# A change to a kernel

A Trainium2 kernel in raw Bass. Each change is traced through the code before it is run; then its result is given, and at the end why.

## The inputs

From the reference program:

~~~python
D_MODEL = 1024
BATCH = 1
SEQ = 1024
DEPTH = 1
DEC_BATCH = 1
DEC_SEQ = 256
PAST_LEN = 128
D_MIX = D_MODEL
HY_WIDTH = D_MIX // 2
HY_STREAMS = 3
SHORT_CONV = 3
FILT_BANDS = 16
FILT_EMB = 1 + 2 * FILT_BANDS
FILT_HIDDEN = 64
DECAY_TARGET = 1e-2
FAST_DECAY_PCT = 0.3
SLOW_DECAY_PCT = 1.5
N_HEADS = 8
QK_NOPE = 64
QK_ROPE = 32
QK_DIM = QK_NOPE + QK_ROPE
V_DIM = 64
MLA_WIDTH = N_HEADS * V_DIM
Q_LORA = 256
KV_LORA = 128
ROPE_THETA = 10000.0
Q_BLOCK = 128
D_FF = 4 * D_MODEL
PLE_DIM = 256
EPS = 1e-6
IN_COLS = HY_STREAMS * HY_WIDTH + Q_LORA + KV_LORA + QK_ROPE
kernel_name = "hymba_hyena_mla_encoder"
F32 = jnp.float32
~~~

The reference program's inputs, by name, type and shape:

~~~text
x_prompt: float32 [1, 1024, 1024]
x_sample: float32 [1, 256, 1024]
p_prompt: float32 [1, 1, 1024, 256]
p_sample: float32 [1, 1, 256, 256]
attn_norm_w: float32 [1, 1024]
w_in: float32 [1, 1024, 1952]
conv_w: float32 [1, 3, 1536]
conv_b: float32 [1, 1536]
filt_w1: float32 [1, 33, 64]
filt_b1: float32 [1, 64]
filt_freq: float32 [1, 64]
filt_w2: float32 [1, 64, 64]
filt_b2: float32 [1, 64]
filt_w3: float32 [1, 64, 1024]
filt_bias: float32 [1, 512]
q_a_norm_w: float32 [1, 256]
w_q_b: float32 [1, 256, 768]
kv_a_norm_w: float32 [1, 128]
w_kv_b: float32 [1, 128, 1024]
q_norm_w: float32 [1, 96]
k_norm_w: float32 [1, 96]
hy_out_norm_w: float32 [1, 512]
mla_out_norm_w: float32 [1, 512]
w_out: float32 [1, 1024, 1024]
mlp_norm_w: float32 [1, 1024]
w_mlp1: float32 [1, 1024, 4096]
w_mlp2: float32 [1, 4096, 1024]
w_ple_gate: float32 [1, 1024, 1024]
w_ple_proj: float32 [1, 256, 1024]
ple_norm_w: float32 [1, 1024]
~~~

## The kernel

This version passes the check below. Parts that the changes do not touch are left out, as marked.

~~~python
import math
from contextlib import ExitStack
import numpy as np
import concourse.bass as bass
from concourse import mybir
F32 = mybir.dt.float32
F32R = mybir.dt.float32r
ALU = mybir.AluOpType
ACT = mybir.ActivationFunctionType
AX = mybir.AxisListType
P = 128
D = 1024
LP, LS = 1024, 256
T = LP + LS
KD = D // P
# ... lines 16 to 20 left out
TOKENS = [(0, 512), (512, 512), (1024, 256)]
TZ = T + 1
# ... lines 23 to 38 left out
B_GATE = B_PLE + 2
B_END = B_GATE + 8
J_IN = 0
J_ATT = J_IN + 16
# ... lines 43 to 52 left out
COUNT = {kc: n + 1 for n, kc in enumerate(sum((list(t) for t in LOWS), []))}
# ... lines 54 to 71 left out
    def settle(self, but=0):
# ... lines 73 to 77 left out
        self.before, self.per = self.start + self.count, per
# ... lines 79 to 82 left out
def build(nc, A, OUT):
    with ExitStack() as ctx:
# ... lines 85 to 93 left out
        PRM, LSUM, NMAX, CON, RING = 0, 384, 704, 736, 1760
# ... lines 95 to 108 left out
        ones, ident = con[:, 0:P], con[:, P:2 * P]
        wst = [at(f"wst{s}", 1024, RING + 4096 * s) for s in range(2)]
        wh = [at(f"wh{s}", 1024, RING + 4096 * (2 + s), F32R) for s in range(2)]
        wl = [at(f"wl{s}", 1024, RING + 4096 * (4 + s), F32R) for s in range(2)]
# ... lines 113 to 117 left out
        msx, epsx, eps2x, epsq, rxi, kvv, kvf = [
            at(n, 10, SMALL + 384 + 64 * k)
            for k, n in enumerate(["msx", "epsx", "eps2x", "epsq", "rxi", "kvv", "kvf"])]
# ... lines 121 to 123 left out
        XH = at("XH", KD * T, R1, F32R)
        XL = at("XL", KD * T, R1 + KD * TB, F32R)
# ... lines 126 to 130 left out
        xt = [at(f"xt{n}", D, o) for n, o in enumerate(
# ... lines 132 to 145 left out
        x1c = cv[:, T + TZ + 2:T + 2 * TZ + 2]
# ... lines 147 to 168 left out
        ctab, kroped, tabq = [at(n, T, R3 + k * TB) for k, n in enumerate(["ctab", "kroped", "tabq"])]
# ... lines 170 to 183 left out
        qh, ql, kh, kl = [[at(f"{n}{s}", T, R1 + (8 + 4 * s + k) * TB, F32R) for s in range(2)]
                          for k, n in enumerate(["qh", "ql", "kh", "kl"])]
        qsq0 = x1c[:, 0:T]
# ... lines 187 to 191 left out
        hyh = [at(f"hyh{k}", T, o, F32R) for k, o in enumerate([R3 + 2 * TB, R3, R3 + TB, R2])]
# ... lines 193 to 200 left out
        dsq, dss, drc, dt = [at(n, T, R3 + k * TB) for k, n in enumerate(["dsq", "dss", "drc", "dt"])]
        X = at("X", KD * T, R4)
        xhl = at("xhl", 8 * T, R2, F32R)
        xh = [tok(xhl, k) for k in range(4)] + [tok(XH, k) for k in range(4)]
        xl = [tok(xhl, 4 + k) for k in range(4)] + [tok(XL, k) for k in range(4)]
# ... lines 206 to 211 left out
        def raw(name, h=None):
            t = tiles[name][0]
            return t[:, :] if h is None else t[:, h * HALF:(h + 1) * HALF]
# ... lines 215 to 220 left out
        def slot(i):
# ... lines 222 to 250 left out
        def sub(t, k):
            return t[:, k * P:(k + 1) * P]
        def spare(j):
            s = j % 2 * 3 * BANK + T
            return ps[:, s:s + 10]
# ... lines 256 to 292 left out
        pq_mm, c_sq, c_f, c_hi, c_lo = [sem(n) for n in ("pq_mm", "c_sq", "c_f", "c_hi", "c_lo")]
# ... lines 294 to 364 left out
        def conv_out(i):
            c, u = part(i)
            return zc[:, c * TZ:(c + 1) * TZ] if u == 1 else x1c[:, :]
        def spectrum_ready(g):
            return 1 if g in (1, 9) else 2 if g in (0, 5, 3, 7) else 3
        def kb(n, m=None):
            return K[:, n * BANK:(n + 1 if m is None else m) * BANK]
# ... lines 372 to 405 left out
        def _(sp):
            def load_block(b, slot):
                sp.dma_start(wst[slot][:, :], A["wb"][b if b < B_MLP else b - NPROD]).then_inc(w_loaded[slot], 16)
            def load_next(b, slot):
                sp.wait_ge(w_lo, b - 1)
                load_block(b, slot)
# ... lines 412 to 423 left out
            def load_key_scale(j):
                if j >= 3:
                    sp.wait_ge(c_f, 6 * j - 6)
                elif j == 1:
                    sp.wait_ge(acc_free, J_IN + 16)
# ... lines 429 to 496 left out
            sp.wait_ge(acc_free, J_IN + 10)
            sp.dma_start(A["lat"][0][64:P], x1c[64:P, 0:T]).then_inc(latr_out, 16)
# ... lines 499 to 501 left out
            sp.dma_start(x1c[:, 0:T], A["kvd"].broadcast_to([P, T])).then_inc(kvb_in, 16)
# ... lines 503 to 506 left out
            sp.dma_start(A["lk"][0], x1c[:, 0:T]).then_inc(lat_out, 16)
# ... lines 508 to 510 left out
            sp.wait_ge(acc_free, J_IN + 11)
# ... lines 512 to 518 left out
            sp.wait_ge(acc_free, J_IN + 12)
# ... lines 520 to 709 left out
            for c, (o, n) in enumerate(TOKENS):
# ... lines 711 to 714 left out
        def _(act):
            fn = nc.scalar.activation
            def split(b, free=None):
                act.wait_ge(w_loaded[b % 2], 16 * ((b if b < B_MLP else b - NPROD) // 2 + 1))
                if free is not None:
                    act.wait_ge(*free)
                fn(wh[b % 2][:, :], wst[b % 2][:, :], ACT.Copy).then_inc(w_hi, 1)
            def split_att(b, free=None):
                act.wait_ge(w_loaded[b % 2], 16 * (b // 2 + 1))
                if free is not None:
# ... lines 725 to 741 left out
            def middle_tap(i):
                act.wait_ge(acc_free, J_IN + i + 1)
# ... lines 744 to 765 left out
            def split_at(i):
                split(B_IN + i, (mm_done, J_IN + i - 1))
# ... lines 768 to 807 left out
            act.wait_ge(mm_done, J_IN + 9)
            act.wait_ge(z_mul, CT)
            fn(x1c[:, 0:T], acc(J_IN + 8), ACT.Square).then_inc(kv_sq, 1)
            act.wait_ge(conv_done, 8)
            act.wait_ge(acc_free, J_IN + 8)
            fn(hraw[:, 0:T], acc(J_IN + 8), ACT.Identity, scale=par("kv_a")).then_inc(acc_free, 1)
            split_at(10)
            act.wait_ge(kv_var, 1)
            fn(x1c[0:64, 0:T], acc(J_IN + 9)[64:P, :], ACT.Copy).then_inc(kr_half, 1)
# ... lines 817 to 822 left out
            fn(x1c[:, 0:T].bitcast(F32R), hraw[:, 0:T], ACT.Copy).then_inc(lat_hi, 1)
            split_at(12)
            def query_latent(k):
                act.wait_ge(mm_done, J_IN + 11 + k)
                if k == 0:
                    act.wait_ge(lat_out, 32)
                else:
                    fn(kvv[:, :], spare(J_IN + 11), ACT.Copy).then_inc(lq_ev, 1)
                fn(x1c[:, 0:T], acc(J_IN + 10 + k), ACT.Square).then_inc(lq_sq, 1)
                if k:
                    act.wait_ge(lq_out, 16)
                act.wait_ge(acc_free, J_IN + 10 + k)
                fn(hraw[:, 0:T], acc(J_IN + 10 + k), ACT.Identity, scale=par("q_a", k)).then_inc(acc_free, 1)
# ... lines 836 to 852 left out
            def key_part(q):
                pair, i = q // 3, q % 3
                o, n = TOKENS[i]
# ... lines 856 to 886 left out
            split_att(B_ATT, (mm_done, J_IN + 15))
# ... lines 888 to 911 left out
            def operand_hi(j, i, key):
                o, n, _, _ = CHUNK[i]
                step = operand_step(j, i, key)
                act.wait_ge(c_f, step + 1)
                if step == 0:
                    act.wait_ge(kp_mm, 9)
                if j >= 2 and step == 6 * j:
                    act.wait_ge(s_mm, TURNS * (j - 1))
                dst = (kh if key else qh)[j % 2]
                fn(dst[:, o:o + n], cfc[step % 2][:, 0:n], ACT.Copy).then_inc(c_hi, 1)
# ... lines 922 to 988 left out
            for n in range(TURNS * NH):
# ... lines 990 to 1005 left out
                if h in (0, 2, 4) and t == 6:
                    split_att(B_ATT + 1 + h, (v_mm, 3 * (h // 2) + 3) if h else (mm_done, J_IN + 16))
# ... lines 1008 to 1042 left out
            def x_part(k):
                fn(xh[k], tok(X, k), ACT.Copy).then_inc(n_hi, 1)
# ... lines 1045 to 1100 left out
            def first_product_out(n):
# ... lines 1102 to 1106 left out
                fn(two(raw(parts[n % 2][0], 0)), slot(7 * n), ACT.Copy).then_inc(p1_read, 1)
# ... lines 1108 to 1161 left out
            for i in range(1, 112):
# ... lines 1163 to 1173 left out
                if i in (13, 14):
                    for at_, tile in enumerate(((parts[i - 13][1], 1), (parts[i - 13][0], 0), (parts[i - 13][1], 0),
# ... lines 1176 to 1192 left out
            for i in range(112):
# ... lines 1194 to 1202 left out
                if i == 106:
# ... lines 1204 to 1206 left out
                    for k in range(2):
                        fn(xh[6 + k], pst[k][:, :], ACT.Copy).then_inc(h_hi, 1)
# ... lines 1209 to 1226 left out
            for m in range(KD):
# ... lines 1228 to 1238 left out
                else:
                    for c, (o, n) in enumerate(TOKENS):
# ... lines 1241 to 1245 left out
        def _(pool):
# ... lines 1247 to 1252 left out
            def operand_lo(j, i, key):
                o, n, _, _ = CHUNK[i]
                step = operand_step(j, i, key)
                pool.wait_ge(c_hi, step + 1)
                hi, lo = (kh, kl) if key else (qh, ql)
                G.tensor_tensor(lo[j % 2][:, o:o + n], cfc[step % 2][:, 0:n], hi[j % 2][:, o:o + n].bitcast(F32),
# ... lines 1259 to 1394 left out
        def _(dve):
            V = nc.vector
            st = Steps(dve, dve_step)
            def split(b, slot):
                dve.wait_ge(w_hi, b + 1)
                V.tensor_tensor(wl[slot][:, :], wst[slot][:, :], wh[slot][:, :].bitcast(F32),
                                ALU.subtract).then_inc(w_lo, 1)
            def split_att(b):
                dve.wait_ge(w_hi, b + 1)
                V.tensor_tensor(wl[b % 2][:, 0:BANK], wst[b % 2][:, 0:BANK], wh[b % 2][:, 0:BANK].bitcast(F32),
                                ALU.subtract).then_inc(w_lo, 1)
            def diagonal(d, col=0):
                st.settle()
                st.link(V.reciprocal(rinv[:, col:col + 10], root[:, col:col + 10]))
                for t in range(10):
                    scale(sub(d, t), ident, rinv[:, col + t:col + t + 1])
# ... lines 1411 to 1439 left out
            def gate_z(c):
                dve.wait_ge(conv_done, 2 * c + 2)
                z = zc[:, c * TZ:(c + 1) * TZ]
                V.tensor_tensor(z, z, x1c[:, :], ALU.mult).then_inc(z_mul, 1)
# ... lines 1444 to 1459 left out
            def normed(i):
                dve.wait_ge(mm_done, J_IN + i + 1)
                if i:
                    dve.wait_ge(conv_done, conv_at(i))
                if i == 12:
                    dve.wait_ge(acc_free, J_IN + 12)
                for c, o, n in SEG:
                    tt(hraw[:, 1 + c:1 + c + n], acc(J_IN + i)[:, o:o + n], rx[:, o:o + n], ALU.mult)
# ... lines 1468 to 1481 left out
            def t_(t, n, m=None):
                return t[:, n * BANK:(n + 1 if m is None else m) * BANK]
# ... lines 1484 to 1662 left out
            dve.wait_ge(mm_done, J_IN + 10)
            dve.wait_ge(acc_free, J_IN + 9)
            st.did(V.scalar_tensor_tensor(kvv[:, :], spare(J_IN + 9), 1.0 / P, epsx[:, :], ALU.mult, ALU.add))
# ... lines 1666 to 1668 left out
            st.link(V.tensor_tensor(x1c[64:P, 0:T], acc(J_IN + 9)[0:64, :], x1c[0:64, 0:T], ALU.add))
            tt(x1c[64:P, 0:T], x1c[64:P, 0:T], rx[64:P, :], ALU.mult)
# ... lines 1671 to 1792 left out
            V.tensor_tensor(hraw[:, 0:T], hraw[:, 0:T], x1c[:, 0:T], ALU.mult).then_inc(lat_n, 1)
            dve.wait_ge(lat_hi, 1)
            V.tensor_tensor(hraw[:, 0:T].bitcast(F32R), hraw[:, 0:T], x1c[:, 0:T], ALU.subtract).then_inc(lat_lo, 1)
# ... lines 1796 to 1820 left out
            dve.wait_ge(mm_done, J_IN + 13)
            V.scalar_tensor_tensor(epsq[:, :], spare(J_IN + 12), EPS / 256, epsq[:, :], ALU.mult, ALU.add
# ... lines 1823 to 1833 left out
            def gate(c):
# ... lines 1835 to 1842 left out
                for q, o, n in SEG:
                    tt(yg[:, o:o + n], y[:, o:o + n], x1c[:, q:q + n], ALU.mult)
# ... lines 1845 to 1883 left out
            def query(j, i):
                o, n, _, _ = CHUNK[i]
                step = operand_step(j, i, False)
                dve.wait_ge(c_sq, 3 * j + i + 1)
                if step >= 2:
                    dve.wait_ge(c_lo, step - 1)
                V.tensor_tensor(cfc[step % 2][:, 0:n], bank(query_bank(j, i), n), tabq[:, o:o + n], ALU.mult
# ... lines 1891 to 1895 left out
            def key(j, i):
# ... lines 1897 to 1899 left out
                step = operand_step(j, i, True)
                dst = cfc[step % 2]
# ... lines 1902 to 1904 left out
                if step >= 2:
                    dve.wait_ge(c_lo, step - 1)
# ... lines 1907 to 2083 left out
            def x_part(k):
                dve.wait_ge(n_hi, KD + 28 + 112 + k + 1)
                V.tensor_tensor(xl[k], tok(X, k), xh[k].bitcast(F32), ALU.subtract).then_inc(n_lo, 1)
            def add_square(m, ready, square=None):
                dve.wait_ge(*ready)
                dve.wait_ge(n_sum, m - 1)
                V.tensor_tensor(dss[:, :], dss[:, :], dsq[:, :] if square is None else square, ALU.add).then_inc(n_sum, 1)
# ... lines 2091 to 2128 left out
            def product_out(i):
# ... lines 2130 to 2134 left out
                def add(to, term):
                    V.tensor_tensor(two(to), slot(i), two(term), ALU.add).then_inc(ps_read, 1)
# ... lines 2137 to 2177 left out
            def output_sum(i):
# ... lines 2179 to 2188 left out
                V.tensor_tensor(two(x), two(x), slot(112 + i), ALU.add).then_inc(ps_read, 1)
# ... lines 2190 to 2248 left out
            for i in range(5, 112):
                if i > 5:
                    product_out(i - 1)
                weight_low(i + 3)
                if i == 6:
                    late_square(7)
                if i == 10:
                    dve.wait_ge(n_rt, 1)
                    V.reciprocal(rinv[:, 0:10], root[:, 0:10]).then_inc(diag_ready, 1)
                if i == 13:
                    held_hidden(0)
                if i == 14:
                    held_hidden(1)
                if i in (109, 110):
                    for kk in range(2):
                        second_lo(0, 2 * (i - 109) + kk)
            product_out(111)
            for i in range(112):
                if i:
                    output_sum(i - 1)
                if i + 3 < 112:
                    weight_low(112 + i + 3)
                if i == 0:
                    for kk in range(4):
                        second_lo(1, kk)
                if i in (1, 2):
                    for kk in range(2 * i - 2, 2 * i):
                        first_t2(kk)
                if i == 4:
                    for kk in range(4):
                        second_lo(2, kk)
                if 4 <= i < 104:
                    second_lo(i // 4 + 2, i % 4)
                if i == 106:
                    for k in range(2):
                        dve.wait_ge(h_hi, 64 + k + 1)
                        V.tensor_tensor(xl[6 + k], pst[k][:, :], xh[6 + k].bitcast(F32), ALU.subtract
                                        ).then_inc(h_lo, 1)
            output_sum(111)
            dve.wait_ge(mm_done, product_done(222))
            split(B_PLE, B_PLE % 2)
            dve.wait_ge(mm_done, product_done(223))
            split(B_PLE + 1, (B_PLE + 1) % 2)
            dve.wait_ge(h_lo, 2)
            for m in range(KD):
                if m:
                    add_square(KD - 1 + m, (pp_sq, m + 1))
                if m in (3, 7):
                    split(B_GATE + m // 4, (B_GATE + m // 4) % 2)
                if m < 6:
                    x_part(m)
            for k in range(6, 8):
                x_part(k)
            dve.wait_ge(n_rt, 2)
            diagonal(drc)
            side_take(1, dss)
            for m in range(KD):
                if m:
                    dve.wait_ge(y_done, m)
                st.link(V.scalar_tensor_tensor(dt[:, :], pp[m], par("ple_norm", m), dss[:, :],
                                               ALU.mult, ALU.mult))
                for c, (o, n) in enumerate(TOKENS if m == 7 else [(0, T)]):
                    dve.wait_ge(acc_free, J_GATE - NPROD + m + 1 + c)
                    V.tensor_tensor(dt[:, o:o + n], dt[:, o:o + n], dsq[:, o:o + n], ALU.mult).then_inc(sig_used, 1)
                    dve.wait_ge(sig_used, m + 1 + c)
                    V.tensor_tensor(tok(X, m)[:, o:o + n], tok(X, m)[:, o:o + n], dt[:, o:o + n], ALU.add).then_inc(y_done, 1)
                if m < 6:
                    split(B_GATE + 2 + m, (B_GATE + m) % 2)
        @block.tensor
        def _(pe):
            mm = nc.tensor.matmul
            def passes(out, terms, first=True, last=True):
                n = len(terms)
                for k, ((ah, al), (bh, bl)) in enumerate(terms):
                    mm(out, ah, bh, start=first and k == 0, stop=False)
                    mm(out, ah, bl, start=False, stop=False)
                    ins = mm(out, al, bh, start=False, stop=last and k == n - 1)
                return ins
            def weights_ready(b):
                pe.wait_ge(w_lo, b + 1)
# ... lines 2329 to 2349 stand in the diff
                    pe.wait_ge(w2_in, 16)
                    pe.wait_ge(filt_sin, 1)
                else:
                    pe.wait_ge(filt_in, 32)
                for o, n in TOKENS:
                    ins = mm(acc(1)[:, o:o + n], w[:, :], x[:, o:o + n], start=True, stop=True)
                ins.then_inc(filt_mm, 1)
            def spread_rows(d, piece, done):
                if piece:
                    ins = mm(bank(6, LS), ones, d[:, 2 * BANK:T], start=True, stop=True)
                else:
                    for n in range(2):
                        ins = mm(bank(6 + n), ones, d[:, n * BANK:(n + 1) * BANK], start=True, stop=True)
                ins.then_inc(done, 1)
            def x_spread(piece):
                if piece:
                    pe.wait_ge(rx_taken, 1)
                else:
                    pe.wait_ge(diag_ready, 1)
                spread_rows(xdiag, piece, rx_sp)
            def kernel_tile(t):
                back, half = t >= 8 and t < 16 or t >= 18, t // 10
                if t >= 2:
                    pe.wait_ge(kern_ev, t - 1)
                else:
                    pe.wait_ge(rx_taken, 2)
                    pe.wait_ge(fhid_split, FHID + 4)
                    pe.wait_ge(fw3_split, FW3 + 2)
                hidden = sub(fstack[half], t % 10)
                mm(bank(6 + t % 2), hidden, fw3h[:, BANK * back:BANK * back + BANK], start=True, stop=False)
                mm(bank(6 + t % 2), hidden, fw3l[:, BANK * back:BANK * back + BANK], start=False, stop=True
                   ).then_inc(filt_mm, 1)
            def kernel_group(n):
                g = ORDER[n]
                pe.wait_ge(ktab_in[n % 2], 16 * (n // 2 + 1))
                pe.wait_ge(y_ready, spectrum_ready(g))
                if n:
                    pe.wait_ge(spec_ev, n)
                for h in range(2):
                    for k in range(2):
                        ins = mm(bank(6 + h), sub(ktab[n % 2], 2 * h + k), kb(YMAP[2 * g + k]),
                                 start=(k == 0), stop=(k == 1))
                ins.then_inc(spec_mm, 1)
            def z_turn(t):
                col = t * P + (t >= 8)
                if t == 0:
                    pe.wait_ge(z_mul, CT)
                    pe.wait_ge(spec_ev, GROUPS)
                if t >= 2:
                    pe.wait_ge(zt_ev, t - 1)
                for c in range(CT):
                    ins = nc.tensor.transpose(bank(6 + t % 2)[:, c * P:(c + 1) * P],
                                              zc[:, c * TZ + col:c * TZ + col + P], ident)
                ins.then_inc(zt_mm, 1)
            def z_forward(u):
                n, half = u // 2, u % 2
                g = ORDER[n]
                pe.wait_ge(tab_in[n % 2], 16 * (n // 2 + 1))
                pe.wait_ge(y_ready, 3 + spectrum_ready(g))
                if u >= 2:
                    pe.wait_ge(inv_ev, u - 1)
                for h in range(2):
                    for k in range(2):
                        ins = mm(bank(6 + u % 2)[:, 256 * h:256 * h + 256], sub(tab[n % 2], 2 * h + k),
                                 kb(YMAP[2 * g + k])[:, 256 * half:256 * half + 256], start=(k == 0), stop=(k == 1))
                ins.then_inc(zf_mm, 1)
            def z_inverse(u):
                n, half = u // 2, u % 2
                g = ORDER[n]
                pe.wait_ge(p_ready, u + 1)
                for c in range(2):
                    for h in range(2):
                        o = 256 * half + P * c
                        ins = mm(bank(6 + u % 2)[:, 256 * c:256 * c + 256], kb(YMAP[2 * g + h])[:, o:o + P],
                                 tab[n % 2][:, BANK + 256 * h:BANK + 256 * h + 256], start=(h == 0), stop=(h == 1))
                ins.then_inc(inv_mm, 1)
            def units(s):
                if s:
                    z_inverse(2 * s - 2)
                    z_inverse(2 * s - 1)
                if s < GROUPS:
                    z_forward(2 * s)
                    z_forward(2 * s + 1)
# ... lines 2433 to 2443 stand in the diff
                if q == 0:
                    pe.wait_ge(kq_sum, 11)
                if q >= 2:
                    pe.wait_ge(kp_ev, q - 1)
                for a, b in ((wkh, LH), (wkh, LL), (wkl, LH)):
                    ins = mm(bank(6 + q % 2, n), sub(a, pair), b[:, 2 * T + o:2 * T + o + n],
                             start=(a is wkh and b is LH), stop=(a is wkl))
                ins.then_inc(kp_mm, 1)
            def key_tokens(t):
                if t == 0:
                    pe.wait_ge(wk_lo, 1)
                    pe.wait_ge(lk_in, 32)
                    pe.wait_ge(acc_free, J_IN + 14)
                    pe.wait_ge(inv_ev, 20)
                if t >= 2:
                    pe.wait_ge(kq_sq, t - 1)
                o = 2 * T + t * P
                for a, b in ((LH, wkh), (LL, wkh), (LH, wkl)):
                    ins = mm(bank(key_bank(t)), a[:, o:o + P], b[:, :], start=(a is LH and b is wkh), stop=(b is wkl))
                ins.then_inc(kq_mm, 1)
            def rotary_sums(tiles):
                pe.wait_ge(kr_sq, 1)
                for t in tiles:
                    ins = mm(kss[:, t:t + 1], sub(krsq[64:P, :], t), ones[64:P, 0:1], start=True, stop=True)
                if 9 in tiles:
                    ins.then_inc(kss_mm, 1)
            def kv_turn():
                pe.wait_ge(kvf_ready, 1)
                pe.wait_ge(zt_ev, 10)
                nc.tensor.transpose(bank(6, P)[0:10, :], kvf[:, :], ident).then_inc(turned, 1)
            def key_scale_turn():
                pe.wait_ge(kinvt_ready, 1)
                pe.wait_ge(acc_free, J_IN + 15)
                nc.tensor.transpose(bank(0, P)[0:80, :], kinvt[:, :], ident).then_inc(turned, 1)
            xs = [(tok(XH, k), tok(XL, k)) for k in range(KD)]
            def block(i, aside, waits=()):
                weights_ready(B_IN + i)
# ... lines 2481 to 2487 stand in the diff
                if k == 2:
                    filter_layer(1)
            def x_norm(k):
                if k == 5:
                    x_spread(0)
                if k == 6:
                    x_spread(1)
                if k == 7:
                    kernel_tile(0)
            def two_tiles(k):
                kernel_tile(2 * k + 1)
                kernel_tile(2 * k + 2)
            def last_tiles(k):
                if k < 3:
                    kernel_tile(17 + k)
            def sample_groups(k):
                if k in (1, 3):
                    kernel_group(k // 2)
            def even_groups(k):
                if k % 2 == 0:
                    kernel_group(2 + k // 2)
            def odd_groups(k):
                if k % 2 == 1:
                    kernel_group(6 + k // 2)
            def turns(k):
                for t in {4: (0, 1, 2), 5: (3, 4, 5), 6: (6, 7), 7: (8, 9)}.get(k, ()):
                    z_turn(t)
            def kv_variance(k):
                if k == 2:
                    kv_sums()
            def first_units(k):
                if k == 3:
                    kv_turn()
                if k == 4:
                    pe.wait_ge(rows_ready, 1)
                if k in (4, 7):
                    units(k // 7)
            def middle_units(k):
                units(2 + k)
                if k == 4:
                    query_latent_sums(0)
            def last_units(k):
                if k == 0:
                    units(10)
                if k == 4:
                    query_latent_sums(1)
            def first_keys(k):
                for t in {6: (0, 1, 2, 3), 7: (4, 5, 6, 7, 8, 9)}.get(k, ()):
                    key_tokens(t)
                    if t in (5, 7):
                        rotary_sums(range(5 * (t // 2 - 2), 5 * (t // 2 - 2) + 5))
            def last_keys(k):
                for q in {0: (0, 1), 1: (2, 3), 2: (4, 5), 3: (6, 7, 8), 5: (9, 10, 11)}.get(k, ()):
                    key_piece(q)
                if k == 2:
                    key_scale_turn()
                if k == 4:
                    for i in range(3):
                        query(0, i)
                if k in (6, 7):
                    query_sums(0, range(5 * (k - 6), 5 * (k - 6) + 5))
                if k == 7:
                    value(0, 0)
            def query(j, i):
                o, n, _, _ = CHUNK[i]
                w, e = B_ATT % 2, j % 2
                if i == 0:
                    weights_ready(B_ATT + j // 2 * 2)
                    if j:
                        pe.wait_ge(qs_ev, j)
                        pe.wait_ge(v_lo, 3 * ((j + 1) // 2) if j % 2 else 3 * (j // 2) + 1)
                    else:
                        pe.wait_ge(lq_lo, 2)
                        pe.wait_ge(rows_ready, 2)
                elif j:
                    pe.wait_ge(c_f, operand_step(j, i - 1, False) + 1)
                for k in range(2):
                    s_ = 2 * e + k
                    for a, b in ((wh, LH), (wh, LL), (wl, LH)):
                        ins = mm(bank(query_bank(j, i), n), sub(a[w], s_), b[:, k * T + o:k * T + o + n],
                                 start=(k == 0 and a is wh and b is LH), stop=(k == 1 and a is wl))
                ins.then_inc(pq_mm, 1)
            def query_sums(j, tiles=range(10)):
# ... lines 2571 to 2575 left out
                for t in tiles:
                    ins = mm(bank(7)[:, t:t + 1], sub(qsq1 if j else qsq0, t), selq, start=True, stop=True)
                if 9 in tiles:
                    ins.then_inc(qs_mm, 1)
            def value(p, i):
                _, _, ta, tb = CHUNK[i]
                b = (B_ATT + 1) % 2
                vh, vl = (wvh, wvl) if p == 0 else (sub(wh[b], 0), sub(wl[b], 0))
# ... lines 2584 to 2629 left out
            def scores(n):
# ... lines 2631 to 2640 left out
                if t == SAMPLE:
                    for e in range(2):
                        for a, b in ((0, 0), (0, 1), (1, 0)):
                            ins = mm(bank(n % 2 * 2)[:, e * LS:e * LS + LS], sub(q[a], 8 + e), k[b][:, LP:T],
                                     start=(a == 0 and b == 0), stop=(a == 1))
                else:
                    for a, b in ((0, 0), (0, 1), (1, 0)):
                        for m in range(2):
                            ins = mm(bank(n % 2 * 2 + m), sub(q[a], TILE[t]), k[b][:, m * BANK:(m + 1) * BANK],
# ... lines 2650 to 2661 left out
            def values(g):
# ... lines 2663 to 2670 left out
                for n, kt in enumerate(kts):
                    for part in (pth, ptl):
                        ins = mm(pair_out(0, P), vs_[p % 2][:, kt * 256 + e * P:kt * 256 + (e + 1) * P],
                                 part[g % 2][:, n * 256:(n + 1) * 256],
                                 start=(n == 0 and part is pth), stop=(n == len(kts) - 1 and part is ptl))
                ins.then_inc(pv_mm, 1)
            def hyena_sums(tiles):
                pe.wait_ge(mix_add, 3)
                pe.wait_ge(qs_ev, 8)
                for t in tiles:
                    ins = mm(bank(7)[:, t:t + 1], sub(hsq[0], t), ones[:, 0:1], start=True, stop=True)
# ... lines 2682 to 2686 left out
            def output_sums(k, half):
# ... lines 2688 to 2690 left out
                for t in range(5 * half, 5 * half + 5):
                    ins = mm(bank(7, 80).rearrange("p (h t) -> p h t", h=NH)[:, 2 * k:2 * k + 2, t], sub(osq[k], t),
# ... lines 2693 to 2715 left out
            def side_sums(q, tiles=range(10)):
                pe.wait_ge(n_sum, (q + 1) * (KD - 1))
                for t in tiles:
                    ins = mm(bank(6)[:, t:t + 1], sub(dss, t), ones[:, 0:1], start=True, stop=True)
# ... lines 2720 to 2724 left out
            def side_spread(q, part):
                pe.wait_ge(diag_ready, 2 + q)
                if part:
                    pe.wait_ge(side_free, 1)
                    ins = mm(bank(6, LS), ones, drc[:, 2 * BANK:T], start=True, stop=True)
                else:
                    for n in range(2):
                        ins = mm(bank(6 + n), ones, drc[:, n * BANK:(n + 1) * BANK], start=True, stop=True)
                ins.then_inc(side_mm, 1)
            def asides(q, *at):
                steps = [lambda: side_sums(q), lambda: side_spread(q, 0), lambda: side_spread(q, 1)]
                return {k: [f] for k, f in zip(at, steps) if k is not None}
            def half_out(j, b, m, operands, waits=(), aside={}):
                weights_ready(b)
                linear(j, j, b % 2, range(4 * (m % 2), 4 * (m % 2) + 4), operands, waits, aside=aside)
            hy_x = [(hyh[k][:, :], hyl[k]) for k in range(CT)]
            hs = list(zip(HH, HL))
# ... lines 2742 to 2744 left out
            half_out(J_HY + 1, B_OUT, 1, hy_x, aside={k: [lambda k=k: output_sums(1 if k < 2 else 3, k % 2)] for k in range(4)})
            half_out(J_HY + 2, B_OUT + 1, 2, hy_x, aside={k: [lambda k=k: output_sums(2, k)] for k in range(2)})
            half_out(J_HY + 3, B_OUT + 1, 3, hy_x, aside={0: [output_factor_turn]})
# ... lines 2748 to 2751 left out
            x2 = list(zip(xh, xl))
            def product(i, xs, waits=(), fresh=True):
                pe.wait_ge(w_lo, weight_lo(i))
                h, l = ring[i % 4]
                out = slot(i)
                for kk in range(4):
                    if waits:
                        pe.wait_ge(*waits[kk])
                    w = slice(kk * P, (kk + 1) * P)
                    for a, b in ((h, hi_of), (h, lo_of), (l, hi_of)):
                        for c in range(2):
                            ins = mm(out[:, c, :], a[:, w], two(b(xs[kk]))[:, c, :],
                                     start=fresh and kk == 0 and a is h and b is hi_of, stop=kk == 3 and a is l, skip_group_check=not fresh)
# ... lines 2765 to 2790 left out
            for m in range(KD):
# ... lines 2792 to 2795 left out
                linear(J_PLE + m, J_PLE + m + 1, (B_PLE + m // 4) % 2, (2 * (m % 4), 2 * (m % 4) + 1),
                       x2[6:8], [(h_lo, 1), (h_lo, 2)])
            for m in range(2):
                weights_ready(B_GATE + m)
                linear(J_GATE + m, J_GATE + m + 1, (B_GATE + m) % 2, range(KD), x2,
                       [(n_lo, KD + 28 + 112 + 1 + k) for k in range(KD)] if m == 0 else (),
                       aside=asides(1, None, None, 0) if m else asides(1, 3, 6))
            for m in range(2, 6):
                weights_ready(B_GATE + m)
                linear(J_GATE + m, J_GATE + m + 1, (B_GATE + m) % 2, range(KD), x2)
            weights_ready(B_GATE + 6)
            linear(J_GATE + 6, J_GATE + 7, B_GATE % 2, range(KD), x2)
            weights_ready(B_GATE + 7)
            slot_ready(J_GATE + 7)
            last = (B_GATE + 7) % 2
            for o, n in TOKENS:
                ins = passes(acc(J_GATE + 8)[:, o:o + n],
                             [((sub(wh[last], k), sub(wl[last], k)), (x2[k][0][:, o:o + n], x2[k][1][:, o:o + n]))
# ... lines 2814 to 2858 left out
def rotary_tables():
# ... lines 2860 to 2864 left out
    q = np.float32(QK ** -0.5) * np.concatenate([np.ones((64, T), np.float32), rot])
    return q.astype(np.float32), np.concatenate([rot, rot]).astype(np.float32)
def selections():
    con = np.concatenate([np.ones((P, P)), np.eye(P)], 1)
# ... lines 2869 to 2875 left out
SWAP = list(range(16, 32)) + list(range(0, 16))
# ... lines 2877 to 2974 left out
~~~

## The check

Each version is built for the chip and then run in the instruction-level simulator with its race detector on. The run must end, and the outputs must be finite and agree with the reference within bounds. A version can fail by a data race, a semaphore race, a deadlock, NaN or inf, wrong values, a read of memory that it has not written, or a refusal by the build. The simulator fills memory that was never written with NaN and refuses most reads of bytes that still belong to an earlier tile.

## Change 1, to the kernel above

~~~diff
--- before.py
+++ after.py
@@ -2329,21 +2329,31 @@
             def slot_ready(j):
                 if j >= 2:
                     pe.wait_ge(acc_free, (j if j < J_PLE else j - NPROD) - 1)
-            def linear(j, jslot, slot, subs, xs, waits=(), first=True, last=True, aside={}, stacked=False):
+            def linear(j, jslot, slot, subs, xs, waits=(), first=True, last=True, aside={}, stacked=False, by_step=False):
                 if first:
                     slot_ready(j)
-                for k, (s, (xh, xl)) in enumerate(zip(subs, xs)):
+                ks = list(zip(subs, xs))
+                if waits or by_step:
+                    order = [(k, TOKENS) for k in range(len(ks))]
+                else:
+                    order = [(k, [chunk]) for chunk in (TOKENS[2], TOKENS[0], TOKENS[1]) for k in range(len(ks))]
+                columns, told = 0, 0
+                for place, (k, chunks) in enumerate(order):
+                    s, (xh, xl) = ks[k]
                     if waits:
                         pe.wait_ge(*waits[k])
-                    for o, n in TOKENS:
+                    for o, n in chunks:
                         for a, b in ((wh, xh), (wh, xl)) if stacked else ((wh, xh), (wh, xl), (wl, xh)):
                             ins = mm(acc(jslot)[:, o:o + n], sub(a[slot], s), b[:, o:o + n],
                                      start=(first and k == 0 and a is wh and b is xh),
-                                     stop=(last and k == len(subs) - 1 and (b is xl if stacked else a is wl)))
-                    if last and k == len(subs) - 1:
+                                     stop=(last and k == len(ks) - 1 and (b is xl if stacked else a is wl)))
+                        columns += n
+                    if last and place == len(order) - 1:
                         ins.then_inc(mm_done, 1)
-                    for step in aside.get(k, ()):
-                        step()
+                    while told < len(ks) and columns >= (told + 1) * T - (0 if told == len(ks) - 1 else 256):
+                        for step in aside.get(told, ()):
+                            step()
+                        told += 1
             def filter_layer(layer):
                 w, x = [(fw1, feat), (fw2, fhid)][layer]
                 if layer:
@@ -2433,11 +2443,11 @@
             def kv_sums():
                 pe.wait_ge(kv_sq, 1)
                 for t in range(10):
-                    mm(spare(J_IN + 9)[:, t:t + 1], sub(x1c, t), ones[:, 0:1], start=False, stop=False)
+                    mm(spare(J_IN + 9)[:, t:t + 1], sub(x1c, t), ones[:, 0:1], start=False, stop=False, skip_group_check=True)
             def query_latent_sums(k):
                 pe.wait_ge(lq_sq, k + 1)
                 for t in range(10):
-                    mm(spare(J_IN + 11 + k)[:, t:t + 1], sub(x1c, t), ones[:, 0:1], start=False, stop=False)
+                    mm(spare(J_IN + 11 + k)[:, t:t + 1], sub(x1c, t), ones[:, 0:1], start=False, stop=False, skip_group_check=True)
             def key_piece(q):
                 pair, i = q // 3, q % 3
                 o, n = TOKENS[i]
@@ -2481,7 +2491,7 @@
                 if i == 1:
                     pe.wait_ge(filt_lin, 2)
                 linear(J_IN + i, J_IN + i, (B_IN + i) % 2, range(KD), xs, waits,
-                       aside={k: [lambda k=k: aside(k)] for k in range(KD)}, stacked=i == 9)
+                       aside={k: [lambda k=k: aside(k)] for k in range(KD)}, stacked=i == 9, by_step=i >= 14)
             def nothing(k):
                 pass
             def second_layer(k):
~~~

### Trace

1. Hunks in order.
 - Hunk 1 rewrites `linear`. It gains `by_step=False` and a list `ks`. Without `waits` or `by_step` the loop runs chunk by chunk (`TOKENS[2], TOKENS[0], TOKENS[1]`). It touches the `acc(jslot)` banks, `mm_done`, and the moments at which asides run, now set by `columns` and `told`.
 - Hunk 2 adds `skip_group_check=True` to the matmuls of `kv_sums` and `query_latent_sums`, which write `spare(...)`.
 - Hunk 3 passes `by_step=i >= 14` from `block`.

2. Order and flags. `T` = 1280 and chunks are (0,512), (512,512), (1024,256). For `KD` = 8 the new list has 24 places: chunk 1024 for k = 0..7, chunk 0 for k = 0..7, chunk 512 for k = 0..7. `start=(first and k == 0 and a is wh and b is xh)` is true once per chunk, at its k = 0. `stop` is true at k = 7 on the last product, again once per chunk. Each chunk lies in its own 2 KiB bank: columns 0–511, 512–1023 and 1024–1279. The Trainium skill's PSUM page says that a starting matmul clears the written bits of its own bank only. The start on chunk 0 therefore cannot damage the finished sum of chunk 1024. Every chunk still receives all eight k terms.

3. `stop` used `len(subs) - 1` before and uses `len(ks) - 1` now. The two differ only if `xs` is shorter than `subs`. The printed calls give 8 with 8 (`xs`, `x2`), 4 with 4 (`range(4 * (m % 2), ...)`, `hy_x` of `CT` pairs, with `hyh` showing four), and 2 with 2 (`x2[6:8]`). This closes on those lengths.

4. `mm_done`. `if last and place == len(order) - 1: ins.then_inc(mm_done, 1)` sits on the last matmul of chunk 512, k = 7. Could a reader see chunk 512 unfinished? The tensor engine page states that matmuls start and complete in program order, so the increment follows all three chunks. There is one increment per call, as before.

5. Aside schedule, chunk order with eight steps. The thresholds are 1024, 2304, 3584, 4864, 6144, 7424, 8704 and 10240. `columns` is 1024 after four places, so aside 0 runs there. It is 2048 after chunk 1024, 2560 after one step of chunk 0 (aside 1), 3584 after three (aside 2), 5120 after six (aside 3), 6144 after eight (aside 4). In chunk 512 it is 7680 after three (aside 5), 8704 after five (aside 6), and 10240 at the end (aside 7). The last uses 0 instead of 256, so it runs after the increment, as it used to.
 With four steps the thresholds are 1024, 2304, 3584 and 5120. They are met at the end of chunk 1024, at 2560, at 3584 and at the end. `told` reaches `len(ks)` in both cases, so no aside is lost.

6. Step order under `by_step` or `waits`. `columns` is 1280(k+1) after step k. Aside k needs at most that; aside k+1 needs at least 1280(k+2) − 256, which is larger. So aside k runs exactly after step k, as before. With two steps (PLE) it is the same.

7. Deadlock? Asides keep their mutual order, and all but the last still come before `mm_done`. The last still follows it. Nothing an aside waits for can lie on this call's `mm_done` when it did not before. All matmuls of a call without `waits` depend on waits ahead of the loop (`weights_ready`, `slot_ready`), so the new position of an aside adds no cycle.

8. The spare columns. `s = j % 2 * 3 * BANK + T` puts `spare(9)` at columns 1280–1289 of the odd slot, in the bank of chunk 1024. `kv_sums` uses `start=False` and needs clear bits there. It belongs to `kv_variance`, k == 2: `kv_sq` comes after `mm_done` ≥ 9, and the reader of `spare(J_IN + 9)` waits `mm_done` ≥ 10, so block 9 carries it. Aside 2 now runs at 3584, after chunk 1024 is complete. Its start at k = 0 cleared the bank, and the matmuls there set bits only on columns 1024–1279. So each spare column is overwritten with its sum, and no later start of the block touches that bank. Stacked mode starts on `(wh, xh)` as well.

9. The two later sums. `query_latent_sums(0)` runs at aside 4 of the block whose spare is 11, with `spare(11)` read after `mm_done` ≥ 12 (`query_latent(1)`). `query_latent_sums(1)` runs likewise with `spare(12)`, read after `mm_done` ≥ 13. At aside 4 `columns` is 6144, so chunk 1024 is closed. The sums are still ahead of the last matmul carrying `mm_done`, so the readers remain covered.

10. The group check. The accumulation group of chunk 1024 has had its `stop` when these sums are issued, where formerly it was open. `skip_group_check` is an argument that `product` already passes (`skip_group_check=not fresh`), so the name is legal. What the check does with a trailing `stop=False` is not printed; the flag is aimed at precisely that check, and the chip's flags make `last_mm` without effect.

11. Does the earlier touch of chunk 1024's bank race with a reader of the earlier occupant? `slot_ready(j)` precedes every matmul, and the former k = 0 step touched all three banks before any aside. No wait inside an aside ever protected the call's own accumulator banks, so the dependency is the same.

12. Operands released by an aside. This is the sharper question: with chunk order, tile k is not finished when aside k runs. `XL` starts at `R1 + KD * TB`, and `qh[0]` at `R1 + 8 * TB`, the same bytes. `operand_hi` at step 0 waits `kp_mm` ≥ 9, produced in `last_keys` at k == 3, and then overwrites the first `XL` tile. Chunk order would leave chunk 512 of that tile unread. `last_keys` depends on key pieces after `key_tokens`, which waits `acc_free` ≥ `J_IN + 14`, so they lie in the last two blocks. `by_step=i >= 14` keeps both in step order, and tile 0 is consumed at k = 0.

13. Blocks below 14 with asides on banks 6 and 7 (`kernel_tile`, `units`, `z_turn`): `XH` and `XL` must survive to block 15, so no aside may release them. `wh`/`wl` are refilled under `mm_done`. `filter_layer` uses `acc(1)` and is done before block 1 by `filt_lin` ≥ 2.

14. `x1c` is read by the sums. Its rewrite by `query_latent(1)` waits `mm_done` ≥ 12, after the sums in block 11; the latent rewrite waits `mm_done` ≥ 10. Both stay ordered.

15. Output products. `half_out` with `output_sums` and `output_factor_turn` at `J_HY + 1` to `J_HY + 3` now runs in chunk order, asides in bank 7. A writer that follows an output sum and overwrites a `hyh` tile would be exposed, but the destinations of those writers are left out. The gate call m = 1 has aside 0 `side_spread(1, 1)`; its consumer leads to `dt`, `dss` and `X`, not `x2`, so it closes.

16. Weighing. Flags, counts, asides and spare columns all close. The riskiest new access is the late read of `XL` tiles against `qh`, closed by `by_step=i >= 14`; then the spare sums after a closed group, closed by the bank clear at k = 0 and `skip_group_check=True`. The unseen writers after the output sums leave some doubt. The forecast is a pass.

Verdict before the run: it passes the check (chance of passing: 80 in 100).

### Result

The version passed the check. It also gave the right result on a Trainium2 chip.

## Why change 1 passed

A near version failed with a data race:

~~~text
RaceCondition: Single-core race (core 0)
WRITE(kh0_142) without proper synchronization with prior op READ(XL_75) which is PE instruction #1518, but this WRITE is only synchronized with PE instructions through #1510.
Prior Instruction I-9698 :  PE Matmult out=[dt.float32@ps_set+2048:[[4096, 128], [1, 512]]] in=[dt.float32r@XL_75_set+3072:[[10240, 128], [1, 512]], dt.float32r@wh1_61_set+256:[[1024, 128], [1, 128]]] start_tensor_calc=False stop_tensor_calc=False tile_size=(128, 128) tile_position=(0, 0) 
[cut]
~~~

From that version to this one:

~~~diff
--- before.py
+++ after.py
@@ -2330,9 +2330,9 @@
                 if j >= 2:
                     pe.wait_ge(acc_free, (j if j < J_PLE else j - NPROD) - 1)
-            def linear(j, jslot, slot, subs, xs, waits=(), first=True, last=True, aside={}, stacked=False):
+            def linear(j, jslot, slot, subs, xs, waits=(), first=True, last=True, aside={}, stacked=False, by_step=False):
                 if first:
                     slot_ready(j)
                 ks = list(zip(subs, xs))
-                if waits:
+                if waits or by_step:
                     order = [(k, TOKENS) for k in range(len(ks))]
                 else:
@@ -2492,5 +2492,5 @@
                     pe.wait_ge(filt_lin, 2)
                 linear(J_IN + i, J_IN + i, (B_IN + i) % 2, range(KD), xs, waits,
-                       aside={k: [lambda k=k: aside(k)] for k in range(KD)}, stacked=i == 9)
+                       aside={k: [lambda k=k: aside(k)] for k in range(KD)}, stacked=i == 9, by_step=i >= 14)
             def nothing(k):
                 pass
~~~

`XL` begins at `R1 + KD * TB`; `qh[0]`, `ql[0]`, `kh[0]` and `kl[0]` lie on its tiles 0 to 3. `operand_hi` at step 0 waits for `kp_mm` 9. In `last_keys`, `key_piece(8)` is issued at aside 3 and `query(0, i)` at aside 4, while later matmuls of block 15 still run.

With `by_step=i >= 14`, each step finishes all three chunks before its aside, so both asides follow every read of tiles 0 to 3. The Trainium skill states that matmuls complete in program order, so those counts cover the reads.

The near version lacked that argument. In chunk order aside 4 ran at 6144 columns, with all of chunk 512 to come. The message fits: `XL_75_set+3072` is 2 × 1280 + 512, tile 2 at chunk 512; `wh1_61_set+256` is weight step 2; `ps_set+2048` is the odd slot's 1536 + 512. `kh0` lies on that tile. After aside 4, steps 0 and 1 take six matmuls and the second of step 2 reads `XL`: the eighth, as #1518 is to #1510. So #1510 is likely the last matmul of `query(0, 2)`. The rule that the write must be ordered after this read comes from the message; the overlap comes from the code.

The trace in hindsight. The forecast was right, and step 12 decided it: it found the later operands laid over `XL` and `by_step=i >= 14` as the protection. Step 12 stopped at `qh[0]` and "tile 0 is consumed at k = 0"; the reported write is `kh0` on tile 2, and tiles 0 to 3 are all consumed by aside 3 in step order. The counts of step 5 hold on recount. Step 10 left the group check open, and step 15 the writers after the output sums; the pass settles both for the simulator, and the right result on the chip is evidence there. Step 7 argued the absence of a cycle only generally.

To carry over. When a matmul loop is reordered to run one output chunk at a time, check every semaphore raised by work inside the loop: if it lets another engine overwrite an operand tile or a part of it, all chunks' reads of the overwritten bytes must still come before the increment.
